# A change to a kernel

A Trainium2 kernel in raw Bass. Each change is traced through the code before it is run; then its result is given, and at the end why.

## The inputs

From the reference program:

~~~python
D_MODEL = 2048
BATCH = 1
SEQ = 256
DEPTH = 1
PLE_DIM = 256
R_HEADS = 16
R_HEAD = 64
R_WIDTH = R_HEADS * R_HEAD
DECAY_LORA = 64
AAA_LORA = 64
GATE_LORA = 160
R_GN_EPS = 64e-5
RWKV_COLS = 3 * R_WIDTH + DECAY_LORA + AAA_LORA + GATE_LORA
M_HEADS = 8
M_QK = 64
M_V = 128
M_WIDTH = M_HEADS * M_V
CONV_K = 4
CHUNK = 128
M_NORM_EPS = 1e-6
MLSTM_COLS = 2 * M_HEADS * M_QK + 2 * M_WIDTH + 2 * M_HEADS
GATE_COLS = 2 * D_MODEL
IN_COLS = RWKV_COLS + MLSTM_COLS + GATE_COLS
N_GROUPS = 4
EXPERTS_PER_GROUP = 8
N_EXPERTS = N_GROUPS * EXPERTS_PER_GROUP
TOP_K = 2
D_EXPERT = 512
MOE_BLOCK = 128
LN_EPS = 1e-5
ALPHA = (2 * DEPTH) ** 0.25
BETA = (8 * DEPTH) ** -0.25
F32 = jnp.float32
DEPTH_2 = 2
CHUNK_2 = 64
N_LEFT_CHUNKS = 8
BAND = (N_LEFT_CHUNKS + 1) * CHUNK_2
A_HEADS = 16
A_HEAD_DIM = 64
A_WIDTH = A_HEADS * A_HEAD_DIM
MAX_REL = 128
N_REL = 2 * MAX_REL + 1
S5_WIDTH = D_MODEL // 2
S5_GROUP = 16
S5_GROUPS = S5_WIDTH // S5_GROUP
S5_STATE = 64
DT_MIN = 0.001
def setup_inputs(seed=0):
    out = dict(first_inputs(seed))
    for name, value in second_inputs(seed + 1).items():
        if name != "x":
            out[name + "_2"] = value
    return out
def setup_inputs(seed=0):
    import zlib
    import numpy as np
    out = dict(_drawn_inputs(seed))
    spreads = {}
    factors = {'w_w2': 8.0,
     'a0': 8.0,
     'w_a2': 3.093,
     'k_k': 8.0,
     'k_a': 8.0,
     'r_k': 4.726,
     'lnx_w': 8.0,
     'lnx_b': 8.0,
     'conv_b': 8.0,
     'i_bias': 55.023,
     'f_bias': 34.712,
     'mh_w': 8.0,
     'b_gate': 8.0,
     'ln1_b': 4.366,
     'b_rg': 8.0,
     'b_re': 8.0,
     'ln2_b': 4.585,
     'norm_even_g_2': 6.531,
     'rel_bias_2': 4.551,
     's5_lambda_re_2': 64.0,
     's5_lambda_im_2': 58.488,
     's5_log_dt_2': 61.32,
     's5_b_re_2': 64.0,
     's5_b_im_2': 64.0,
     's5_c_re_2': 64.0,
     's5_c_im_2': 64.0,
     'w_glu_2': 4.812,
     'b_glu_2': 64.0,
     'norm_odd_g_2': 2.888}
    for name, (base, spread) in spreads.items():
        noise = np.random.default_rng([zlib.crc32(name.encode()), seed]).standard_normal(out[name].shape)
        drawn = base * np.exp(spread * noise) if base else spread * noise
        out[name] = __import__('jax').numpy.asarray(drawn.astype(out[name].dtype))
    for name, factor in factors.items():
        out[name] = (out[name] * factor).astype(out[name].dtype)
    return out
~~~

## The kernel

This version passes the check below. Parts that the changes do not touch are left out, as marked.

~~~python
import math
from itertools import chain
from contextlib import ExitStack
import concourse.bass as bass
from concourse import mybir
F32 = mybir.dt.float32
F32R = mybir.dt.float32r
ALU = mybir.AluOpType
ACT = mybir.ActivationFunctionType
AX = mybir.AxisListType
CAP = 64
LORA = ("w_w2", "w_a2", "w_g2")
# ... lines 13 to 19 left out
        self.known = known
# ... lines 21 to 27 left out
class Engine:
# ... lines 29 to 34 left out
        self.at = None
# ... lines 36 to 38 left out
    def wait_ge(self, *events):
        for event in events:
            if event is None or event not in self.counts.known and not self.counts.last:
                continue
            name, value = self.counts.known[event]
            if self.had.get(name, 0) < value:
                self.e.wait_ge(self.counts.sem(name), value)
                self.had[name] = value
    def then_inc(self, ins, event=None):
        self.n += 1
        ins.then_inc(self.counts.sem(self.raised), 1)
        self.at = (self.raised, self.n)
# ... lines 51 to 53 left out
    def names(self, event):
        self.counts.made[event] = self.at
    def ordered(self):
        if self.at is not None and self.had.get(self.at[0], 0) < self.at[1]:
            self.e.wait_ge(self.counts.sem(self.at[0]), self.at[1])
            self.had[self.at[0]] = self.at[1]
    def load(self, event, pairs):
        name = f"landed_{event[0]}"
        for out, in_ in pairs:
            self.e.dma_start(out, in_).then_inc(self.counts.sem(name), 16)
        self.loaded[name] = self.loaded.get(name, 0) + 16 * len(pairs)
        self.counts.made[event] = (name, self.loaded[name])
    def meet(self, k):
        self.counts.made["meet", self.name, k] = self.at
        for o in ("pe", "dve", "act", "pool"):
            if o != self.name and self.counts.known.get(("meet", o, k)):
                self.wait_ge(("meet", o, k))
class Ring:
    def __init__(self, psum, places):
        self.psum = psum
# ... lines 74 to 78 left out
class Tensor(Engine):
# ... lines 80 to 82 left out
        self.stream = stream
        self.ident = ident
        self.uses = 0
    def take(self, *key, of=(0, 1, 2, 3)):
        r = self.ring
        n = self.uses
        i = min(of, key=lambda k: -1 if r.last[k] is None else r.last[k])
        if r.last[i] is not None:
            self.wait_ge(("free", self.stream.tag, r.last[i]))
        r.last[i] = n
        self.uses += 1
        r.made[key] = (n, i)
        return r.of(i)
    def then_inc(self, ins, event=None):
        self.counts.made["summed", self.stream.tag, event] = len(self.stream.made)
        return super().then_inc(ins, event)
    def names(self, event):
        self.counts.made["summed", self.stream.tag, event] = len(self.stream.made)
        super().names(event)
    def mm(self, o, l, r, start, stop, event=None):
        ins = self.e.matmul(o, l, r, start=start, stop=stop, skip_group_check=True)
        if event is not None:
            self.then_inc(ins, event)
    def tr(self, o, i, event=None):
        k = i.shape[0]
        ins = self.e.transpose(o, i, self.ident[0:k, 0:k])
        if event is not None:
            self.then_inc(ins, event)
    def piece(self, name, e, r0, kt, c0, n, rows=128, halved="dve"):
# ... lines 112 to 115 left out
        if w.known and w.known[j] != spec:
            raise ValueError("the order of the pieces changed")
        self.wait_ge(("halved" if halved else "landed", w.tag, j))
        return j, *w.views(j, spec)
class Stream:
    def __init__(self, tag, bufs, known, look, turn):
# ... lines 122 to 127 stand in the diff
        self.halves = {}
        h = 0
        for j, spec in enumerate(known):
# ... lines 131 to 135 left out
        return next((j for j, spec in enumerate(self.known) if spec[0] == name), 0)
# ... lines 137 to 147 left out
class Work(Engine):
# ... lines 149 to 151 left out
        self.stream = stream
        self.split_n = 0
        self.limit = stream.turn
    def split_to(self, j):
        w = self.stream
        while self.split_n < min(j, len(w.known), self.limit):
# ... lines 158 to 166 left out
            if self.name == "act":
                self.wait_ge(("landed", w.tag, i), before is not None and ("used", w.tag, before) or None)
                self.activation(hi, src, ACT.Copy, event=("hi", w.tag, i))
            else:
                self.wait_ge(("hi", w.tag, i), before is not None and ("used", w.tag, before) or None)
# ... lines 172 to 176 left out
    def bank(self, *key):
        return self.ring.of(self.ring.places.get(key, (0, 0))[1])
    def free(self, *key):
        self.counts.made["free", self.stream.tag, self.ring.places.get(key, (0, 0))[0]] = self.at
    def put(self, ins, event=None):
# ... lines 182 to 185 left out
    def activation(self, o, i, f, bias=None, scale=1.0, event=None):
        self.ordered()
        if bias is None:
            self.put(self.e.activation(o, i, f, scale=scale), event)
        else:
            self.put(self.e.activation(o, i, f, bias=bias, scale=scale), event)
    def copy(self, o, i, scale=1.0, event=None):
        self.activation(o, i, ACT.Copy, scale=scale, event=event)
class Vector(Work):
    def __init__(self, e, counts, ring, stream):
        super().__init__(e, "dve", counts, ring, stream)
    def copy(self, o, i, scale=None, event=None):
        self.ordered()
        if scale is None:
            self.put(self.e.tensor_copy(o, i), event)
        else:
            self.put(self.e.tensor_scalar(o, i, scale, None, ALU.mult), event)
    def rcp(self, o, i, event=None):
        self.ordered()
        self.put(self.e.reciprocal(o, i), event)
    def mset(self, o, value, event=None):
        self.ordered()
        self.put(self.e.memset(o, value), event)
    def tt(self, o, a, b, op, event=None):
        self.ordered()
        self.put(self.e.tensor_tensor(o, a, b, op), event)
    def ts(self, o, a, s1, s2, o1, o2=None, event=None):
        self.ordered()
        if o2 is None:
            self.put(self.e.tensor_scalar(o, a, s1, None, o1), event)
        else:
            self.put(self.e.tensor_scalar(o, a, s1, s2, o1, o2), event)
    def stt(self, o, a, s, b, o1, o2, event=None):
        self.ordered()
        self.put(self.e.scalar_tensor_tensor(out=o, in0=a, scalar=s, in1=b, op0=o1, op1=o2), event)
    def red(self, o, i, op, event=None):
        self.ordered()
        self.put(self.e.tensor_reduce(o, i, AX.X, op), event)
    def scan(self, o, d0, d1, init, o0, o1, event=None):
        self.ordered()
        self.put(self.e.tensor_tensor_scan(o, d0, d1, init, o0, o1), event)
    def bn_stats(self, o, i, event=None):
        self.ordered()
        self.put(self.e.bn_stats(o, i), event)
    def bn_aggr(self, o, i, event=None):
        self.ordered()
        self.put(self.e.bn_aggr(o, i), event)
class Pool(Work):
    def __init__(self, e, counts, ring, stream):
        super().__init__(e, "pool", counts, ring, stream)
    def memset(self, o, value, event=None):
        self.ordered()
        self.put(self.e.memset(o, value), event)
    def asel(self, o, i, op, fill, base, pattern, cm, event=None):
# ... lines 240 to 242 left out
    def tt(self, o, a, b, op, event=None):
        self.ordered()
        self.put(self.e.tensor_tensor(o, a, b, op), event)
    def ts(self, o, a, s1, op, event=None):
        self.ordered()
        self.put(self.e.tensor_scalar(o, a, s1, None, op), event)
    def copy(self, o, i, event=None):
        self.ordered()
        self.put(self.e.tensor_copy(o, i), event)
def build(nc, I, out, plan=None, last=False):
    with ExitStack() as ctx:
# ... lines 254 to 256 left out
        psum = ctx.enter_context(nc.psum_tensor("psum", [128, 4096], F32))
        names = [0]
        top = [0]
        def at(o, n, dt=F32):
            names[0] += 1
            assert o + n <= TOT, o + n
            return nc.alloc_sbuf_tensor_at(f"t{names[0]}", [128, n], dt, offset=base + 4 * o)[:, :]
        def alloc(n, dt=F32):
            o = top[0]
            top[0] = o + n + -n % 8
            return at(o, n, dt)
# ... lines 268 to 278 left out
        stream = Stream("s", bufs(6, 3), plan.get("s", []), 2, plan.get("turn", 0))
        ring = Ring(psum, plan.get("ring", {}))
        ident, shiftd, carry, ucent, tri_inc, tri_str = [alloc(128) for _ in range(6)]
        invm_at = top[0]
# ... lines 283 to 285 left out
        cmask, ones, cols, fl = alloc(128), alloc(128), alloc(4), alloc(4)
# ... lines 287 to 290 left out
        xT_at = top[0]
# ... lines 292 to 340 left out
        top[0] = invm_at + 640
        cw = alloc(40).rearrange("p (j k) -> p j k", j=5)
        gb = alloc(4)
        colz = alloc(48).rearrange("p (b k h) -> p b k h", b=2, k=3)
# ... lines 345 to 350 stand in the diff
        vhm = vm.rearrange("p b (h n) -> p b h n", n=128)
        hh = hm.rearrange("p b (h n) -> p b h n", n=128)
        ymT = [at(o, 2048, F32R).rearrange("p (k t) -> p k t", t=256) for o in (yr_at + 4096, mark0 + 16960)]
# ... lines 354 to 371 left out
        slots = [alloc(2048) for _ in range(6)] + [at(xT_at + 2048 * k, 2048) for k in range(4)]
# ... lines 373 to 375 left out
        pT = fm(2)
        sel_ = [alloc(512, F32R).rearrange("p (b s) -> p b s", b=2) for _ in range(2)]
# ... lines 378 to 388 stand in the diff
            wide = [(name, ex, q) for q in range(4) for name in ("w_gate", "w_up") if ex < 32]
# ... lines 390 to 397 stand in the diff
        rsg, rhb, rhT = tm(512), tm(512), fm_r(4)
        markh = mark0
        hT_ = xT
        hTe = at(xT_at, 4096).rearrange("p (k t) -> p k t", t=256)
        top[0] = xT_at + 4096
        uT, zb, qTe, kTe, za = [fm(8) for _ in range(5)]
        vve = tm(1024)
        yT = uT
        s5_at = top[0]
# ... lines 407 to 412 left out
        BT = alloc(1024).rearrange("p (z i c) -> p z i c", z=2, i=4)
        phases, MM = [[[alloc(1024).rearrange("p (i t) -> p i t", i=4) for _ in range(2)] for _ in range(2)]
# ... lines 415 to 427 stand in the diff
        pre = alloc(1536).rearrange("p (j t) -> p j t", j=12)
# ... lines 429 to 449 left out
        def two(v, n):
            return v.unsqueeze(1).broadcast_to([128, 2, n])
# ... lines 452 to 455 left out
        def tensor_program(e):
            pe = Tensor(e, counts, ring, stream, ident)
            def turn_columns(key, src, j, *after, of=(0, 1, 2, 3)):
                v = pe.take(key, j, of=of).rearrange("p (b k t) -> p b k t", b=2, k=4)
                pe.wait_ge(*after)
                for b in range(2):
                    for k in range(4):
                        pe.tr(v[:, b, k, :], src[:, b, 512 * j + 128 * k:512 * j + 128 * k + 128],
                              event=(key, j) if b == 1 and k == 3 else None)
# ... lines 465 to 525 left out
            def some(work, n):
                for _ in range(n):
                    next(work, None)
# ... lines 529 to 557 left out
            def rwkv():
                two_of = (2, 3)
                rest = chain(pieces_b("ml.qk", xT, 16, "w_in", 3360, 1024, of=(0, 1), halves="pool"),
# ... lines 561 to 599 left out
                def take(*key, of=(1, 2, 3)):
                    return pe.take(*key, of=of)
# ... lines 602 to 724 left out
                def take(*key):
                    return pe.take(*key, of=(2, 3))
# ... lines 727 to 788 left out
            def route(of):
                ps = pe.take("mo.route", of=of)
                pe.wait_ge(("mo.wr",), ("landed.route",))
# ... lines 792 to 810 left out
            def slot(name, ex, q):
                i = place[name, ex, q]
                pe.wait_ge(("landed.w", i))
# ... lines 814 to 898 left out
            def beyond():
# ... lines 900 to 909 left out
                p.wait_ge(("re.xc", 0), ("re.xc", 1))
# ... lines 911 to 930 left out
            def native_b(key, xt, wn, c0, ncols, of):
                for ci in range(ncols // 512):
                    ps = pe.take(key, ci, of=of).rearrange("p (m t) -> p m t", m=4)
                    n_k = xt.shape[1]
                    for g0 in range(0, n_k, 2):
                        j, w, _ = pe.piece(wn, None, 128 * g0, 2, c0 + 512 * ci, 512, halved=False)
                        for m in range(4):
                            for k in range(2):
                                pe.mm(ps[:, m, :], w[:, k, 128 * m:128 * m + 128], xt[:, g0 + k, :],
                                      g0 + k == 0 and m % 2 == 0, g0 + k == n_k - 1,
                                      event=("used", "s", j) if m == 3 and k == 1 else None)
                        if g0 == n_k - 2:
                            pe.names((key, ci))
                        yield
            def native_a(key, xt, wn, c0, ncols, of):
                for ci in range(ncols // 512):
                    ps = half(pe.take(key, ci, of=of))
                    n_k = xt.shape[1]
                    for g0 in range(0, n_k, 2):
                        j, w, _ = pe.piece(wn, None, 128 * g0, 2, c0 + 512 * ci, 512, halved=False)
                        for b in range(2):
                            for k in range(2):
                                pe.mm(ps[:, b, :], xt[:, g0 + k, 128 * b:128 * b + 128], w[:, k, :], g0 + k == 0,
                                      g0 + k == n_k - 1, event=("used", "s", j) if b == 1 and k == 1 else None)
                        if g0 == n_k - 2:
                            pe.names((key, ci))
# ... lines 957 to 967 stand in the diff
                             native_b("ev.zb", hTe, "w_in_even_2", 5120, 1024, (0, 1)),
                             native_b("s5.glu", yT, "w_glu_2", 0, 1024, (0, 1)))
# ... lines 970 to 1040 left out
            def odd():
                queries = pieces_b("od.q", hT_, 16, "w_in_odd_2", 0, 2048, of=(0, 1))
                for j, part in enumerate(((0,), (0, 1), (1, 2), (2, 3, 3))):
# ... lines 1044 to 1049 left out
                    for i in part:
                        pe.wait_ge(("od.hT", i))
# ... lines 1052 to 1123 left out
            pe.wait_ge(("landed.p",))
# ... lines 1125 to 1133 left out
            for j, part in enumerate(((0,), (0, 1), (1, 2), (2, 3, 3))):
# ... lines 1135 to 1137 left out
                for i in part:
                    pe.wait_ge(("l1.Tc", i))
# ... lines 1140 to 1155 left out
                beyond()
                pe.wait_ge(("re.end", "dve"), ("re.end", "act"))
# ... lines 1158 to 1172 stand in the diff
        def vector_program(e):
            v = Vector(e, counts, ring, stream)
# ... lines 1175 to 1184 left out
            def head_norm(y, tmp_, s, nh_, n, eps, key, *after):
# ... lines 1186 to 1201 left out
                v.wait_ge((key + ".std",))
# ... lines 1203 to 1210 left out
            def rwkv():
                def pb(k):
                    return two(par[k], 1024)
                v.wait_ge(("landed.par",))
# ... lines 1215 to 1256 left out
            def rwkv_half(b, hg, ending):
# ... lines 1258 to 1294 left out
                for l in range(1, 6):
# ... lines 1296 to 1301 left out
                    elif l == 4:
                        v.ahead_of(*K("rw.mv"))
                        v.wait_ge(K("rw.mv"))
# ... lines 1305 to 1359 left out
                def end():
                    vb = v_[:, b, 512 * hg:512 * hg + 512].rearrange("p (a h n) -> p a h n", a=2, n=64)
                    cs = slice(512 * hg, 512 * hg + 512)
                    v.wait_ge(("rw.std", b, hg))
# ... lines 1364 to 1366 left out
                    v.wait_ge(("landed.ln", b, hg))
# ... lines 1368 to 1372 left out
            def gate_rows():
                ps = v.bank("ml.if")
                v.wait_ge(("ml.if",), ("landed.if",))
# ... lines 1376 to 1379 left out
            def mlstm():
# ... lines 1381 to 1475 left out
                v.wait_ge(("landed.ml",))
                v.tt(hm, hm, two(mhw, 1024), ALU.mult)
                v.more(1)
                for ci in range(2):
                    cs = slice(512 * ci, 512 * ci + 512)
# ... lines 1481 to 1485 left out
            def add_and_sum(key, ci, alpha=1.0):
                v.ahead_of(key, ci)
                cs = slice(512 * ci, 512 * ci + 512)
# ... lines 1489 to 1493 left out
            mv = lst[:, 48:52].rearrange("p (b k) -> p b k", b=2)
            mean, var = mv[:, :, 0], mv[:, :, 1]
            spread, stdev, inv = lst[:, 52:54], lst[:, 54:56], lst[:, 56:58]
# ... lines 1497 to 1499 left out
            def root_mean_square(key, halves=0):
# ... lines 1501 to 1503 left out
                v.ts(spread, spread, 1e-6, None, ALU.add, event=(key + ".var",))
                v.split_to(halves)
                v.wait_ge((key + ".std",))
                v.rcp(inv, stdev)
# ... lines 1508 to 1531 stand in the diff
                v.ts(spread, var, 1e-5, None, ALU.add, event=("l1.var",))
                v.split_to(first + 1)
                v.wait_ge(("l1.std",))
                v.rcp(inv, stdev)
                v.wait_ge(("landed.l1",))
                for j, (mid, end) in enumerate(((2, 2), (3, 4), (5, 6), (7, 8))):
                    cs = slice(512 * j, 512 * j + 512)
                    for b in range(2):
                        xc = x[:, b, cs]
# ... lines 1541 to 1628 left out
            def select(g):
                if g > 1:
                    v.wait_ge(("mo.xg", g - 2, 3))
# ... lines 1632 to 1637 left out
            def moe():
# ... lines 1639 to 1661 left out
                def scattered(ex):
                    for b in range(2):
                        for c in range(2):
                            a4 = acc[:, b, :].rearrange("p (h c n) -> p c h n", h=2, c=2)[:, c]
                            v.wait_ge(("mo.sc", ex, b, c))
                            v.tt(a4, a4, half(v.bank("mo.sc", ex, b, c)), ALU.add)
                            v.free("mo.sc", ex, b, c)
# ... lines 1669 to 1674 stand in the diff
                        crowded.append(e.value_load(flag, min_val=0, max_val=1))
                    if ex < 28 and ex % 4 == 0:
# ... lines 1677 to 1685 left out
            def beyond():
# ... lines 1687 to 1693 left out
                for ex in range(32):
# ... lines 1695 to 1707 left out
                    for ci in range(4):
                        cs = slice(512 * ci, 512 * ci + 512)
# ... lines 1710 to 1727 left out
            def softmax_norm(key, u, sc, mx, halves=0):
# ... lines 1729 to 1731 left out
                for b in range(2):
# ... lines 1733 to 1735 left out
                    v.tt(parts[b], parts[b], mx[:, 2, b, :].unsqueeze(2).broadcast_to([128, 4, n]), ALU.mult,
                         event=(key + ".norm", u) if b else None)
# ... lines 1738 to 1743 stand in the diff
                    s4 = scs[u % 2].rearrange("p (h x) -> p h x", h=4)
                    v.wait_ge(("ev.s", u, 1), ("landed.bw",))
# ... lines 1746 to 1916 left out
            def odd():
                v.ahead_of("od.f")
                v.wait_ge(("od.f",), ("landed.bf",))
# ... lines 1920 to 1981 left out
            for ci, c in enumerate(range(0, 3360, 512)):
# ... lines 1983 to 1986 left out
                v.wait_ge(("ur.shift", ci), ("landed.mu",))
# ... lines 1988 to 2017 left out
            v.wait_ge(("landed.x2",))
            for ci in range(4):
# ... lines 2020 to 2022 left out
                if ci == 2:
                    v.wait_ge(("pl.T",))
# ... lines 2025 to 2030 left out
            for c in range(4):
                cs = slice(512 * c, 512 * c + 512)
# ... lines 2033 to 2049 left out
                v.wait_ge(("re.end", "pe"), ("re.end", "act"))
            v.had = {}
# ... lines 2052 to 2063 stand in the diff
            root_mean_square("r2", first + 1)
            for b in range(2):
                v.ts(diag[b], ident, inv[:, b:b + 1], None, ALU.mult, event=("r2.diag", b))
# ... lines 2067 to 2078 left out
            v.wait_ge(("landed.r3",))
            for ci in range(4):
                cs = slice(512 * ci, 512 * ci + 512)
# ... lines 2082 to 2084 left out
        def scalar_program(e):
# ... lines 2086 to 2095 left out
            def std(key, o, i, *n):
                a.wait_ge((key + ".var", *n))
                a.activation(o, i, ACT.Sqrt, event=(key + ".std", *n))
# ... lines 2099 to 2105 left out
            def rwkv():
# ... lines 2107 to 2116 left out
                for c in range(2):
                    cs = slice(512 * c, 512 * c + 512)
# ... lines 2119 to 2173 left out
            def mlstm():
                def gate(c):
                    for m in range(4):
# ... lines 2177 to 2179 left out
                        a.activation(mixT[:, 4 * c + m, :], a.bank("mi.gr", c)[:, 256 * m:256 * m + 256], ACT.Sigmoid,
                                     bias=bg[:, 4 * c + m:4 * c + m + 1], event=("mi.gr.s", c) if m == 3 else None)
                    a.free("mi.gr", c)
                log_sigmoid("ml", R[2], 8)
                a.wait_ge(("landed.if",))
                for j in range(8):
                    a.activation(qc[:, j, :], qk[j // 4][:, j % 4, :], ACT.Identity, bias=cw[:, 4, j:j + 1],
                                 scale=cw[:, 3, j:j + 1], event=("ml.tap",))
# ... lines 2188 to 2235 left out
            def moe():
                def gathered(g, kq):
                    a.wait_ge(("mo.xg", g, kq))
                    if g > 1:
                        a.wait_ge(("mo.gu", 4 * g - 5))
# ... lines 2241 to 2243 left out
                def gates_and_ups(ex):
                    a.wait_ge(("mo.gu", ex))
# ... lines 2246 to 2277 left out
            def beyond():
# ... lines 2279 to 2285 left out
                for ex in range(32):
# ... lines 2287 to 2293 left out
                    r.wait_ge(("re.T", ex))
# ... lines 2295 to 2298 left out
            def even():
                a.wait_ge(("landed.s5",))
# ... lines 2301 to 2306 left out
                def leave(key, o, ci, scale=1.0, tokens=False):
                    ps = a.bank(key, ci)
                    a.wait_ge((key, ci))
                    a.activation(o, half(ps) if tokens else ps.rearrange("p (m t) -> p m t", m=4), ACT.Copy, scale=scale,
                                 event=(key + ".c", ci))
                    a.free(key, ci)
                def gate(key, dst, ci):
# ... lines 2314 to 2321 stand in the diff
                    if j:
                        a.wait_ge(("s5.gelu", j - 1))
                        a.activation(gz, gz, ACT.Tanh, scale=math.sqrt(2 / math.pi), event=("s5.tanh", j - 1))
                    if j < 2:
                        leave("ev.q", qTe[:, c4, :], ci, scale=0.125)
# ... lines 2327 to 2379 left out
            def odd():
# ... lines 2381 to 2394 left out
                for u in range(4):
# ... lines 2396 to 2400 left out
                    if u > 1:
                        a.wait_ge(("od.oT", u - 2))
# ... lines 2403 to 2426 left out
            for c in range(4):
                for m in range(4):
# ... lines 2429 to 2431 left out
                    a.activation(gated[c][:, m, :], a.bank("mi.gm", c)[:, 256 * m:256 * m + 256], ACT.Sigmoid,
                                 bias=bg[:, 16 + 4 * c + m:17 + 4 * c + m], event=("mi.gm.s", c) if m == 3 else None)
# ... lines 2434 to 2438 left out
            for ci in range(4):
                a.ahead_of("mi.o", ci)
                if ci == 0:
                    a.wait_ge(("landed.route",))
# ... lines 2443 to 2464 left out
            a.stage("even")
            a.activation(lst[:, 63:64], ones[:, 0:1], ACT.Sqrt)
# ... lines 2467 to 2479 stand in the diff
            a.stage("odd")
            a.split_to(stream.first("w_in_odd_2") + 2)
            a.activation(lst[:, 63:64], ones[:, 0:1], ACT.Sqrt)
            std("r2", lst[:, 54:56], lst[:, 52:54])
            first = stream.first("w_in_odd_2")
            for j, end in enumerate((3, 4, 6, 8)):
                a.split_to(first + end)
                a.wait_ge(("od.T", j))
                for k in range(4 * j, 4 * j + 4):
                    a.activation(hT_[0][:, k, :], a.bank("od.T", j)[:, 256 * (k % 4):256 * (k % 4) + 256], ACT.Identity,
                                 bias=cols[:, 2:3], scale=gains[1][:, k:k + 1], event=("od.Th", k // 2))
# ... lines 2491 to 2495 left out
            for ci in range(4):
                cs = slice(512 * ci, 512 * ci + 512)
                a.wait_ge(("out.h", ci))
                a.load(("landed.out", ci), [(whole[:, :, cs], hn[:, :, cs])])
            a.wait_ge(("landed.out", 3))
        def pool_program(e):
# ... lines 2502 to 2519 left out
            for l in range(6):
                b = 1 << l
                g.memset(pairs, 0.0)
                mv = pairs.rearrange("p (n h r) -> p n h r", h=2, r=b)[:, :, 1, :]
# ... lines 2524 to 2539 left out
            def along(name):
                return I[name][0].partition_broadcast(128)
# ... lines 2542 to 2548 left out
            for b in range(2):
                for hg in range(2):
                    for l in range(6):
# ... lines 2552 to 2558 left out
                        if l == 3:
# ... lines 2560 to 2563 left out
                            g.load(("landed.ln", b, hg), [(lnx[:, k, :], I[n][0, 512 * hg:512 * hg + 512].partition_broadcast(128))
                                                          for k, n in enumerate(("lnx_w", "lnx_b"))])
            g.ahead_of("ml.if")
            g.stage("mlstm")
            g.wait_ge(("rw.out",))
# ... lines 2569 to 2575 stand in the diff
            g.load(("landed.route",), [(wr[:, :, 0:4], I["w_rg"][0].rearrange("(k p) n -> p k n", p=128)),
                                       (wr[:, :, 4:36], I["w_re"][0].rearrange("(k p) n -> p k n", p=128)),
                                       (br[0:1, 0:4], I["b_rg"]), (br[0:1, 4:36], I["b_re"])])
            g.load(("landed.p",), [(pt, I["p"][0, 0].rearrange("(b p) d -> p b d", p=128))])
# ... lines 2580 to 2584 left out
            g.meet(7)
            g.load(("landed.s5",), [(lr, I["s5_lr"]), (li, I["s5_li"]),
                                    (ld[0:64, :], I["s5_ld"][0].partition_broadcast(64)),
                                    (ld[64:128, :], I["s5_ld"][1].partition_broadcast(64)),
                                    (bre, I["s5_bre"]), (bim, I["s5_bim"]), (cre, I["s5_cre"]), (cim, I["s5_cim"]),
# ... lines 2590 to 2595 stand in the diff
                g.tt(o[0], o[0], t, ALU.subtract, event=p_)
                g.tt(o[1], a[0], b[1], ALU.mult)
# ... lines 2598 to 2623 left out
            def make_phases(j, *after):
# ... lines 2625 to 2627 left out
                steps = [z[:, j4, :].unsqueeze(3).broadcast_to([128, 4, 8, 32]) for z in far]
                g.wait_ge(*after)
                product(o, None, ("s5.phases", j), steps, near,
                        scratch.rearrange("p (i a t) -> p i a t", i=4, a=8))
            make_phases(0)
# ... lines 2633 to 2638 stand in the diff
            g.wait_ge(("od.s", 3, 1))
            g.load(("landed.r3",), [(rwt, I["final_norm_g_2"].partition_broadcast(128))])
        def sync_program(e):
            s = Engine(e, "sp", counts)
            def pieces(w, first, end):
                for j in range(first, min(end, len(w.known))):
                    name, ex, r0, kt, c0, n, rows_, halved = w.known[j]
                    m = None if name in ROWS else I[name][0] if ex is None else I[name][0, ex]
                    if name in ROWS:
                        view = I[name].rearrange("p (k n) -> p k n", k=kt)
                    elif name in LORA:
                        view = m[r0:r0 + rows_, :].rearrange("p (k n) -> p k n", k=2)
                    elif name in ("w_gate", "w_up"):
                        view = m.rearrange("(p j) n -> p j n", j=16)[:, r0 // 128:r0 // 128 + kt, :]
                    else:
                        view = m[r0:r0 + 128 * kt, c0:c0 + n].rearrange("(k p) n -> p k n", p=128)
                    i = j - len(w.raw)
                    if i >= 0:
                        s.wait_ge(("halved" if w.known[i][7] else "used", w.tag, i))
                    name_ = f"landed_{w.tag}{j % len(w.raw)}"
                    e.dma_start(w.slot(j, w.known[j]), view).then_inc(counts.sem(name_), 16)
                    counts.made["landed", w.tag, j] = (name_, 16 * (j // len(w.raw) + 1))
# ... lines 2661 to 2670 stand in the diff
                if i > 9:
                    s.wait_ge(("used.w", i - 10))
                elif i > 5:
# ... lines 2674 to 2680 stand in the diff
            for j in range(4):
                s.load((f"landed.in{j}",), [(x[:, :, 512 * j:512 * j + 512], whole[:, :, 512 * j:512 * j + 512])])
                pieces(stream, j, j + 1)
            pieces(stream, 4, gate + 8)
            for i in range(6):
                quarter(i)
# ... lines 2687 to 2692 stand in the diff
                pieces(rest_stream, 0, len(rest_stream.known))
# ... lines 2694 to 2700 stand in the diff
                sync_program(e)
            @block.tensor
# ... lines 2703 to 2719 left out
def kernel(**inputs):
# ... lines 2721 to 2732 left out
    a["s5_ld"] = np.ascontiguousarray(np.asarray(inputs["s5_log_dt_2"])[0].reshape(32, 2).T)
    for k, n in (("s5_bre", "s5_b_re_2"), ("s5_bim", "s5_b_im_2")):
        a[k] = np.ascontiguousarray(np.asarray(inputs[n])[0].reshape(32, 128, 16).transpose(1, 0, 2))
    for k, n in (("s5_cre", "s5_c_re_2"), ("s5_cim", "s5_c_im_2")):
        a[k] = np.ascontiguousarray(
# ... lines 2738 to 2743 stand in the diff
    for k, n, c in (("w_if", "w_in", 5408), ("w_f", "w_in_odd_2", 8192)):
        a[k] = np.ascontiguousarray(np.asarray(inputs[n])[0, :, c:c + 16].reshape(16, 128, 16).transpose(1, 0, 2)
                                    .reshape(128, 256))
# ... lines 2747 to 2750 left out
    for turn in range(3):
# ... lines 2752 to 2758 left out
~~~

## The check

Each version is built for the chip and then run in the instruction-level simulator with its race detector on. The run must end, and the outputs must be finite and agree with the reference within bounds. A version can fail by a data race, a semaphore race, a deadlock, NaN or inf, wrong values, a read of memory that it has not written, or a refusal by the build. The simulator fills memory that was never written with NaN and refuses most reads of bytes that still belong to an earlier tile.

## Change 1, to the kernel above

~~~diff
--- before.py
+++ after.py
@@ -122,6 +122,7 @@
         self.tag = tag
         self.turn = turn
         self.raw, self.hi, self.lo = bufs
+        self.raw = [self.raw[(k - turn) % len(self.raw)] for k in range(len(self.raw))]
         self.known = known
         self.made = []
         self.look = look
@@ -345,6 +346,8 @@
         sm2 = alloc(8 * 16).rearrange("p (k b h) -> p k b h", k=8, b=2)
         bg = alloc(32)
         gains = [at(invm_at + 768 + 16 * k, 16) for k in range(2)]
+        l2c = at(invm_at + 800, 32).rearrange("p (k j) -> p k j", k=2)
+        l2g = at(invm_at + 832, 32).rearrange("p (k j) -> p k j", k=2)
         diag = [shiftd, carry]
         assert top[0] <= invm_at + 896
         R = [rw[0:8, k, :] for k in range(8)]
@@ -378,11 +381,11 @@
         hs = [alloc(256).rearrange("p (f s) -> p f s", f=4) for _ in range(2)]
         sgm = at(gs_at, 256).rearrange("p (f s) -> p f s", f=4)
         top[0] = 0
+        xg = [alloc(4096).rearrange("p (j s) -> p j s", j=16) for _ in range(2)]
         yb = [alloc(1024) for _ in range(2)]
         selT = [alloc(256).rearrange("p (b s) -> p b s", b=2) for _ in range(4)]
         selw = [alloc(256).rearrange("p (b s) -> p b s", b=2) for _ in range(2)]
         gu = alloc(512)
-        xg = [alloc(4096).rearrange("p (j s) -> p j s", j=16) for _ in range(2)]
         assert top[0] == 12288
         loads = []
         for ex in range(33):
@@ -390,8 +393,6 @@
             down = [("w_down", ex - 1, q) for q in range(4) if ex]
             loads += down + wide if ex == 31 else wide + down
         place = {key: i for i, key in enumerate(loads)}
-        loads += [("ln2_w", 0, 0), ("ln2_b", 0, 0)]
-        l2w, l2b = [slots[(len(loads) - 2 + k) % 10] for k in range(2)]
         top[0] = free_from
         rest_stream = Stream("r", bufs(2, 1), plan.get("r", []), 0, 1 << 20)
         rest_ring = Ring(psum, plan.get("rest_ring", {}))
@@ -415,13 +416,14 @@
                       for _ in range(2)]
         Z1, Z2 = [alloc(1024).rearrange("p (i t) -> p i t", i=4) for _ in range(2)]
         gz = alloc(256)
-        squares = [at(xT_at + 4096 + 1024 * k, 1024) for k in range(2)]
-        spread_row = at(xT_at + 6144, 256)
+        squares = [at(xT_at + 4096 + 1024 * k, 1024).rearrange("p (k t) -> p k t", k=4) for k in range(4)]
+        spread_row = gz
         few = [at(6144 + 1024 * k, 1024).rearrange("p (i t) -> p i t", i=32) for k in range(2)]
         far = [at(bre_at + 3072 + 256 * k, 256).rearrange("p (i t) -> p i t", i=32) for k in range(2)]
         scratch = at(bre_at, 1024)
         bw = at(8192, 4096).rearrange("p (h x) -> p h x", h=16)
         top[0] = s5_at
+        l2w, l2b = [at(s5_at + 2048 * k, 2048) for k in range(2)]
         oT = fm(16)
         oTr = fm_r(16)
         scs = [alloc(1536) for _ in range(2)]
@@ -957,11 +959,24 @@
                         yield
             def even():
                 first = native_b("ev.u", hTe, "w_in_even_2", 3072, 1024, (1, 2))
-                for k in range(8):
-                    pe.wait_ge(("ev.hT", 2 * k + 1))
-                    some(first, 1)
+                turn_columns("ev.T", x, 0, ("l2.x", 0), of=(0, 3))
+                for j in range(4):
+                    if j < 3:
+                        turn_columns("ev.T", x, j + 1, ("l2.x", j + 1), of=(0, 3))
+                    for i in (2 * j, 2 * j + 1):
+                        pe.wait_ge(("ev.hT", 2 * i + 1))
+                        some(first, 1)
+                ps = pe.take("r1.sum", of=(0, 3))
+                pe.wait_ge(("r1.squares",))
+                pe.mm(ps[:, 0:256], ones[:, 0:128], squares[0][:, 0, :], True, True, event=("r1.sum",))
                 some(first, 8)
-                rest = chain(native_b("ev.q", hTe, "w_in_even_2", 0, 1024, (0, 1)),
+                def queries():
+                    work = native_b("ev.q", hTe, "w_in_even_2", 0, 1024, (0, 1))
+                    for i in range(16):
+                        if i < 8:
+                            pe.wait_ge(("ev.hTn", i // 2))
+                        yield next(work)
+                rest = chain(queries(),
                              native_b("ev.k", hTe, "w_in_even_2", 1024, 1024, (0, 1)),
                              native_a("ev.v", hTe, "w_in_even_2", 2048, 1024, (0, 1)),
                              native_b("ev.za", hTe, "w_in_even_2", 4096, 1024, (0, 1)),
@@ -1158,15 +1173,6 @@
             pe.had = {}
             pe.meet(7)
             pe.stage("even")
-            total = pe.take("r1.sum", of=(0,))
-            for j in range(5):
-                if j < 4:
-                    turn_columns("ev.T", x, j, ("l2.x", j), of=(1, 2, 3))
-                if j:
-                    pe.wait_ge(("r1.square", j - 1))
-                    for k in range(4):
-                        pe.mm(total[:, 0:256], ones[:, 0:128], squares[(j - 1) % 2][:, 256 * k:256 * k + 256],
-                              j == 1 and k == 0, j == 4 and k == 3, event=("r1.sum", j - 1) if k == 3 else None)
             even()
             pe.stage("odd")
             odd()
@@ -1508,24 +1514,47 @@
             def second_norm():
                 aggregate()
                 v.ts(spread, var, 1e-5, None, ALU.add, event=("l2.var",))
-                first = place["w_down", 31, 3] + 1
-                v.wait_ge(("l2.std",), ("landed.w", first), ("landed.w", first + 1))
+                v.wait_ge(("l2.std",))
                 v.rcp(inv, stdev)
-                for ci in range(4):
-                    cs = slice(512 * ci, 512 * ci + 512)
+                def centred(j):
                     for b in range(2):
-                        xc = x[:, b, cs]
-                        v.stt(xc, xc, mv[:, b, 0:1], l2w[:, cs], ALU.subtract, ALU.mult)
-                        v.stt(xc, xc, inv[:, b:b + 1], l2b[:, cs], ALU.mult, ALU.add, event=("l2.x", ci) if b else None)
-            def scaled_tokens():
-                v.wait_ge(("r1.sum", 3))
+                        xc = x[:, b, 512 * j:512 * j + 512]
+                        v.ts(xc, xc, mv[:, b, 0:1], inv[:, b:b + 1], ALU.subtract, ALU.mult,
+                             event=("l2.x", j) if b else None)
+                def gained(j):
+                    ps = v.bank("ev.T", j).rearrange("p (b k t) -> p k b t", b=2, k=4)
+                    v.wait_ge(("ev.T", j))
+                    for k in range(4):
+                        i = 4 * j + k
+                        if k == 3:
+                            v.wait_ge(("r1.square", j))
+                        v.ts(hTe[:, i, :].rearrange("p (b t) -> p b t", b=2), ps[:, k], l2g[:, 0, i:i + 1],
+                             l2g[:, 1, i:i + 1], ALU.mult, ALU.add, event=("ev.hT", i))
+                    v.free("ev.T", j)
+                centred(0)
+                centred(1)
+                v.wait_ge(("meet", "pe", 7), ("meet", "act", 7), ("meet", "pool", 7))
+                for j in range(4):
+                    gained(j)
+                    if j < 2:
+                        centred(j + 2)
+            def token_scales():
+                v.wait_ge(("r1.sum",))
                 v.ts(spread_row, v.bank("r1.sum")[:, 0:256], 1.0 / 2048, 1e-6, ALU.mult, ALU.add, event=("r1.var",))
                 v.free("r1.sum")
-                v.wait_ge(("r1.std",), ("ev.Tc", 3), ("landed.gains",))
+                v.wait_ge(("r1.std",))
                 v.rcp(spread_row, spread_row)
-                for k in range(16):
-                    v.stt(hTe[:, k, :], hTe[:, k, :], gains[0][:, k:k + 1], spread_row, ALU.mult, ALU.mult,
-                          event=("ev.hT", k))
+            def over_tokens(n):
+                return spread_row.unsqueeze(1).broadcast_to([128, n, 256])
+            def states_in(ci):
+                v.wait_ge(("ev.u", ci))
+                v.tt(uT[:, 4 * ci:4 * ci + 4, :], v.bank("ev.u", ci).rearrange("p (m t) -> p m t", m=4), over_tokens(4),
+                     ALU.mult, event=("ev.u.c", ci))
+                v.free("ev.u", ci)
+            def scaled_tokens(g4):
+                v.wait_ge(("used", "s", stream.turn + 9 + 2 * g4))
+                h4 = hTe[:, 4 * g4:4 * g4 + 4, :]
+                v.tt(h4, h4, over_tokens(4), ALU.mult, event=("ev.hTn", g4))
             def first_norm():
                 first = stream.first("w_pg")
                 aggregate()
@@ -1669,6 +1698,9 @@
                             if ex == 31:
                                 for h in range(2):
                                     sums(v, 24 * b, 2 * c + h, b, 1024 * h + 512 * c)
+                v.wait_ge(("landed.gains",))
+                for k in range(2):
+                    v.tt(l2g[:, k, :], l2c[:, k, :], gains[0], ALU.mult)
                 for ex in range(34):
                     if ex == 16:
                         v.wait_ge(("mo.flagged",))
@@ -1738,6 +1770,11 @@
                     v.more(halves)
             def even():
                 s5_setup()
+                token_scales()
+                states_in(0)
+                for g4 in range(4):
+                    scaled_tokens(g4)
+                states_in(1)
                 s5()
                 def scores(u):
                     pp = (v.bank("ev.s", u, 0), v.bank("ev.s", u, 1))
@@ -2052,12 +2089,11 @@
             v.names(("meet", "dve", 7))
             v.stage("even")
             second_norm()
-            v.wait_ge(("meet", "pe", 7), ("meet", "act", 7), ("meet", "pool", 7))
             for z in pads:
                 v.mset(z, 0.0)
-            scaled_tokens()
             even()
             for ci in range(4):
+                v.wait_ge(("l2.rest", ci))
                 add_and_sum("ev.out", ci)
             v.stage("odd")
             first = stream.first("w_in_odd_2")
@@ -2314,8 +2350,7 @@
                     a.wait_ge((key, ci))
                     a.activation(dst[:, 4 * ci:4 * ci + 4, :], a.bank(key, ci).rearrange("p (m t) -> p m t", m=4),
                                  ACT.Sigmoid, event=(key + "s", ci))
-                for ci in range(2):
-                    leave("ev.u", uT[:, 4 * ci:4 * ci + 4, :], ci)
+                std("r1", spread_row, spread_row)
                 for j in range(9):
                     ci = j % 2
                     c4 = slice(4 * ci, 4 * ci + 4)
@@ -2467,13 +2502,12 @@
             a.meet(7)
             std("l2", lst[:, 54:56], lst[:, 52:54])
             for j in range(4):
-                ps = a.bank("ev.T", j).rearrange("p (b k t) -> p b k t", b=2, k=4)
-                a.wait_ge(("ev.T", j), j > 1 and ("r1.sum", j - 2) or None)
-                a.activation(squares[j % 2].rearrange("p (k b t) -> p b k t", k=4, b=2), ps, ACT.Square,
-                             event=("r1.square", j))
-                a.copy(hTe[:, 4 * j:4 * j + 4, :].rearrange("p k (b t) -> p b k t", b=2), ps, event=("ev.Tc", j))
-                a.free("ev.T", j)
-            std("r1", spread_row, spread_row)
+                ps = a.bank("ev.T", j).rearrange("p (b k t) -> p k b t", b=2, k=4)
+                a.wait_ge(("ev.T", j))
+                for k in range(4):
+                    i = 4 * j + k
+                    a.activation(squares[j][:, k, :].rearrange("p (b t) -> p b t", b=2), ps[:, k], ACT.Square,
+                                 bias=l2c[:, 1, i:i + 1], scale=l2c[:, 0, i:i + 1], event=("r1.square", j))
             even()
             for ci in range(4):
                 a.ahead_of("ev.out", ci)
@@ -2569,7 +2603,7 @@
             g.load(("landed.ml",), [(mhw, along("mh_w"))])
             selector(selm, ("ml.sel",))
             g.wait_ge(("mi.lo", 3))
-            g.load(("landed.gains",), [(gains[0], I["g_even"]), (gains[1], I["g_odd"])])
+            g.load(("landed.gains",), [(gains[0], I["g_even"]), (gains[1], I["g_odd"]), (l2c, I["ln2_c"])])
             g.load(("landed.bf",), [(bf[0:16, 0:1], I["b_forget_2"].rearrange("o h -> h o"))])
             g.load(("landed.x2",), [(x, I["x"][0].rearrange("(b p) d -> p b d", p=128))])
             g.load(("landed.l1",), [(lnw, along("ln1_w")), (lnb, along("ln1_b"))])
@@ -2590,6 +2624,11 @@
                                     (dsk, I["s5_dd"]), (bgl, I["bglu"])])
             g.load(("landed.bw",), [(bw, I["bias_windows"])])
             g.stage("even")
+            for j in range(1, 4):
+                g.wait_ge(("r1.square", j))
+                g.tt(squares[0], squares[0], squares[j], ALU.add)
+            g.tt(squares[0][:, 0:2], squares[0][:, 0:2], squares[0][:, 2:4], ALU.add)
+            g.tt(squares[0][:, 0], squares[0][:, 0], squares[0][:, 1], ALU.add, event=("r1.squares",))
             def product(o, p_, q_, a, b, t):
                 g.tt(o[0], a[0], b[0], ALU.mult)
                 g.tt(t, a[1], b[1], ALU.mult)
@@ -2633,6 +2672,13 @@
             make_phases(1)
             for j in range(6):
                 make_phases(j + 2, ("s5.phased", j))
+            g.wait_ge(("ev.oT", 3), ("ev.oT", 5))
+            g.load(("landed.l2",), [(l2w, along("ln2_w")), (l2b, along("ln2_b"))])
+            g.wait_ge(("landed.l2",))
+            for ci in range(4):
+                cs = slice(512 * ci, 512 * ci + 512)
+                g.tt(x[:, :, cs], x[:, :, cs], two(l2w[:, cs], 512), ALU.mult)
+                g.tt(x[:, :, cs], x[:, :, cs], two(l2b[:, cs], 512), ALU.add, event=("l2.rest", ci))
             g.stage("odd")
             g.wait_ge(("ev.oT", 3), ("ev.oT", 5))
             selector(selo, ("od.sel",))
@@ -2661,10 +2707,8 @@
             gate = stream.first("w_pg")
             def quarter(i):
                 name, ex, q = loads[i]
-                m = I[name][0, ex] if name in ("w_gate", "w_up", "w_down") else None
-                if m is None:
-                    view = I[name][0].partition_broadcast(128)
-                elif name == "w_down":
+                m = I[name][0, ex]
+                if name == "w_down":
                     view = m[128 * q:128 * q + 128, :]
                 else:
                     view = m.rearrange("(p j) n -> p j n", j=16)[:, 4 * q:4 * q + 4, :]
@@ -2674,7 +2718,7 @@
                     s.wait_ge(("used", "s", gate + 27 + 2 * (i - 6)))
                 else:
                     s.wait_ge(("mi.lo", 3))
-                to = slots[i % 10] if name in ("w_down", "ln2_w", "ln2_b") else slots[i % 10].rearrange("p (k n) -> p k n", k=4)
+                to = slots[i % 10] if name == "w_down" else slots[i % 10].rearrange("p (k n) -> p k n", k=4)
                 e.dma_start(to, view).then_inc(counts.sem(f"landed_w{i % 10}"), 16)
                 counts.made["landed.w", i] = (f"landed_w{i % 10}", 16 * (i // 10 + 1))
             whole = I["x"][0].rearrange("(b p) d -> p b d", p=128)
@@ -2687,6 +2731,10 @@
                 pieces(stream, gate + 8 + 4 * i, min(gate + 12 + 4 * i, stream.turn) if i < 5 else stream.turn)
             for i in range(6, len(loads)):
                 quarter(i)
+            s.wait_ge(("mo.gu", 27))
+            pieces(stream, stream.turn, stream.turn + 4)
+            s.wait_ge(("mo.gu", 31))
+            pieces(stream, stream.turn + 4, stream.turn + 6)
             s.wait_ge(("mo.flagged",))
             with e.If(e.value_load(flag, min_val=0, max_val=1) > 0):
                 s.wait_ge(("mo.end", "act"), ("mo.end", "dve"), ("mo.end", "pe"))
@@ -2694,7 +2742,7 @@
                 s.wait_ge(("re.end", "pe"), ("re.end", "dve"), ("re.end", "act"))
             s.had = {}
             s.wait_ge(("mo.end", "act"), ("mo.end", "dve"), ("mo.end", "pe"))
-            pieces(stream, stream.turn, len(stream.known))
+            pieces(stream, stream.turn + 6, len(stream.known))
         with nc.Block() as block:
             @block.sync
             def _(e):
@@ -2738,6 +2786,7 @@
             np.asarray(inputs[n])[0].reshape(32, 2, 16, 64).transpose(1, 3, 0, 2).reshape(128, 32, 16))
     a["s5_dd"] = np.ascontiguousarray(np.asarray(inputs["s5_d_2"])[0].reshape(8, 128).T)
     a["bglu"] = np.ascontiguousarray(np.asarray(inputs["b_glu_2"])[0].reshape(8, 128).T)
+    a["ln2_c"] = np.ascontiguousarray(np.stack([np.asarray(inputs[n])[0].reshape(16, 128).T for n in ("ln2_w", "ln2_b")], 1))
     a["b_gate"] = np.ascontiguousarray(np.asarray(inputs["b_gate"])[0].reshape(32, 128).T)
     for k, n in (("g_even", "norm_even_g_2"), ("g_odd", "norm_odd_g_2")):
         a[k] = np.ascontiguousarray(np.asarray(inputs[n])[0].reshape(16, 128).T)
~~~

### Trace

1. Inventory, in diff order.
- `Stream`: `self.raw` is rotated by `turn`.
- Constants: `l2c` at `invm_at+800`, `l2g` at `invm_at+832`, 32 floats each.
- MoE layout: `xg` moves to 0..8192, the small tiles to 8192..12288.
- `loads`: the two ln2 entries go; `l2w`/`l2b` move to `s5_at`, 4096 floats.
- `squares` becomes four tiles at `xT_at+4096..8192`; `spread_row` becomes `gz`.
- PE: transposes in slots (0,3) interleaved with `ev.u` in (1,2), one `r1.sum`, and `queries()`.
- DVE: `centred`, `gained`, `token_scales`, `states_in`, `scaled_tokens`, the `l2g` products and waits on `l2.rest`.
- ACT: squares with a pointer scale and bias; `std("r1")` moves into `even`.
- Pool: loads `l2c`, sums the squares, applies ln2 to `x` late.
- SP: `quarter` simplified, six pieces issued early. Host: `ln2_c`.

2. Does the rotation keep the semaphores consistent? With six raw tiles, piece `turn` takes index `turn%6`, which is now original tile 0; `turn+5` takes tile 5. `landed_s{j%6}` and `16*(j//6+1)` use j alone and do not move. Reuse still waits for j-6 by the same modulus. For `rest_stream`, `(k - 2^20) % 2` equals k, so nothing moves. Closed.

3. What do the six early pieces overwrite? A native piece has 2*512 = 1024 floats, and 6 raw + 3 hi + 3 lo make 12288, the total asserted for the MoE overlay. The allocator lines are left out; if the raw tiles come first, tiles 0..3 are `xg[0]` (0..4096) and tiles 4,5 are the first half of `xg[1]`. The guard `("mo.gu", 4 * g - 5)` gives 3 for g=2, so a group has four experts. Group 6 (24..27) uses `xg[0]`, group 7 (28..31) `xg[1]`. `s.wait_ge(("mo.gu", 27))` precedes `turn..turn+3` and `("mo.gu", 31)` precedes `turn+4, turn+5`. These events follow the reading matmuls. The tiles `yb`, `selT`, `selw`, `gu` start at 8192, out of reach. Closed under that layout.

4. Entry into the MoE: `selT` now lies over 10240..11264, among hi/lo tiles, which PE reads later than raw tiles. Can it be written too early? Its writer and the tail of the first stream are left out, so this cannot be settled. `xg`, `yb` and `gu` hold products of later PE work, and the Trainium skill states that matmuls complete in program order.

5. Space of the constants: `top[0]` is 640, `cw` 40 gives 680, `gb` padded to 8 gives 688, `colz` gives 736, `sm2` gives 864, `bg` gives 896. So `gains` (768..800), `l2c` (800..832) and `l2g` (832..864) all lie in `sm2` and end where `bg` begins. The load stands behind `("mi.lo", 3)`, after the mLSTM that used `sm2`. No printed later line reads `sm2`.

6. Who orders `l2c` for ACT? DVE waits `("landed.gains",)` in `moe`, three DMAs and 48 counts, then forms `l2g`. DVE later raises `l2.x`, PE waits on it and raises `ev.T`, and ACT waits on that. The chain is complete. Both products have [128,16] operands.

7. The transpose loop by hand. `centred(0)` and `centred(1)` precede the meet wait; PE makes T0, T1 and waits `ev.hT 1`. `gained(0)` writes hT 0..3 and frees T0, then `centred(2)` follows. At j=1 PE needs T0 free and `l2.x 2`; both come without T2. At j=2 it needs T1 free and `l2.x 3`, available after `gained(1)`. At j=3 no transpose is issued and hT 13, 15 are awaited. Eight `some` calls cover the eight pieces of `ev.u 0`. `r1.sum` takes the oldest of slots 0 and 3, freed by `gained(2)`. No cycle here.

8. Do ACT and DVE collide on `ev.T`? A slot holds 1024 columns, two banks; `ps[:, k]` takes b=0 from one and b=1 from the other. ACT reads `ps[:, k]` for Square after `("ev.T", j)`. DVE reads the same banks after the same event, and waits for `("r1.square", j)` only at `if k == 3`. So for k=0..2 the two reads may overlap. The bytes are only read, so no value depends on their order, and the k=3 wait precedes `v.free`, so PE cannot overwrite under ACT. The Trainium skill does say that two engines reading one bank and quadrant at once collide on hardware, reads against reads included. Whether this check's detector counts a read pair is not shown. This remains open as the sharpest risk.

9. Squares: Square(w*x+b) gives the ln2 output squared. Pool waits `r1.square` 1, 2, 3 and adds; ACT is in order, so 3 covers tile 0 too, and for j=1 the tile 0 writes are earlier on ACT. Folding 4 to 2 to 1 leaves one [128,256] row block; the ones matmul with start and stop sums partitions. The scale 1/2048 and 1e-6 match the old formula. `uT` overlays squares 0 and 1, `zb` squares 2 and 3. `states_in(0)` writes after `r1.sum`, which follows `r1.squares`. Closed.

10. `spread_row` is now `gz`. Its last readers are `states_in(1)` and the `scaled_tokens` calls, all before `s5()` on DVE. ACT's Tanh on `gz` starts at j=1 after `s5.gelu 0`. The in-place `std` stands between `r1.var` and the DVE reciprocal. Closed.

11. Scaling `hTe` in place: `ev.u 1` uses pieces `turn+8..turn+15`, piece `turn+8+g` reading k=2g, 2g+1. `scaled_tokens(0)` waits `turn+9` for k 0..3, and `scaled_tokens(3)` waits `turn+15` for k 12..15. Exact. `queries()` waits `i // 2`: i=0 gives 0, i=7 gives 3; the later eight pieces need no wait. Its 16 yields equal two columns of eight pieces. The token scale is applied once to u and once to q, k, v, z. Algebra holds: hT = x*(w*g)+(b*g).

12. Can `s5_setup`, now before `token_scales`, wait for PE work behind `ev.q`? DVE frees `ev.u` and raises `ev.hTn` after it. The body and PE's s5 lines are left out, so no cycle can be shown. ACT's `std("r1")` follows its setup lines, so that side does not invert in print.

13. Late ln2: Pool waits `ev.oT` 3 and 5, loads `l2w`/`l2b` over `s5_at..+4096`, waits `landed.l2`, and updates `x` per column. DVE calls `s5()` before the attention, so the s5 data is spent. The same bytes are `oT`; its even-stage use is left out. `v.wait_ge(("l2.rest", ci))` precedes every `add_and_sum`, and `ev.T` reads of `x` are long over. Pool touches SBUF only. Closed as far as printed.

14. Removing the ln2 entries also removes their `landed.w` waits and the view branches; `loads` now holds only the three weight names, so `m = I[name][0, ex]` is always valid. `ln2_c` stacks to [128,2,16], matching `l2c`.

15. Weighing: no certain fault appears. The open items are the read pair on PSUM in step 8 and the hidden order in steps 4 and 12. The riskiest new writes, the early pieces into `xg`, are closed by `s.wait_ge(("mo.gu", 27))` and its partner at 31. The forecast is a pass, with a bank conflict as the main alternative.

Verdict before the run: it passes the check (chance of passing: 69 in 100).

### Result

The version failed with a data race.

~~~text
PsumBankConflict: PSUM bank conflict (core 0): DVE READ(psum) and the earlier Activation READ(psum) both use PSUM bank 0, partitions 0-31, and nothing orders them: the earlier instruction is Activation instruction #579 and engine DVE is only synchronized with Activation instructions through #578.
Prior Instruction I-43315 : ACT Activation wait:S[act_even]>=2 out=[dt.float32@t168_216_set:[[1024, 128], [1, 256]]] in=[dt.float32@psum_set:[[4096, 128], [512, 2], [1, 128]], dt.float32@t65_113_set+16:[[32, 128], [1, 1]], dt.float32@t65_113_set:[[32, 128], [1, 1]], 0] func=ActivationFunctionType.Square  update:S[act_even]++1
Current Instruction I-36074 : DVE TensorScalarPtr wait:S[dve_even]>=8 out=[dt.float32@t121_169_set:[[4096, 128], [1, 256]]] in=[dt.float32@psum_set:[[4096, 128], [512, 2], [1, 128]], dt.float32@t66_114_set:[[32, 128], [1, 1]], dt.float32@t66_114_set+16:[[32, 128], [1, 1]]] op0=AluOpType.mult reverse0=False op1=AluOpType.add reverse1=False apply_transpose=False is_tensor_scalar_addr=False is_scalar_tensor_tensor=False is_tensor_tensor_scan=False negate_second_output=False  update:S[dve_even]++1
~~~

## Trying a fix

Step 8 found this: Activation #579 is the k=0 Square, and DVE, synchronized through #578, reads PSUM bank 0 in `gained(0)`. All four k share two banks, so every DVE read needs ACT's last Square first; moving the wait ahead of the loop covers all j.

~~~diff
--- before.py
+++ after.py
@@ -1524,9 +1524,7 @@
                 def gained(j):
                     ps = v.bank("ev.T", j).rearrange("p (b k t) -> p k b t", b=2, k=4)
-                    v.wait_ge(("ev.T", j))
+                    v.wait_ge(("ev.T", j), ("r1.square", j))
                     for k in range(4):
                         i = 4 * j + k
-                        if k == 3:
-                            v.wait_ge(("r1.square", j))
                         v.ts(hTe[:, i, :].rearrange("p (b t) -> p b t", b=2), ps[:, k], l2g[:, 0, i:i + 1],
                              l2g[:, 1, i:i + 1], ALU.mult, ALU.add, event=("ev.hT", i))
~~~

`r1.square` of j names ACT's fourth Square, so each bank pair is read by ACT alone, then by DVE alone. ACT waits only for `ev.T`, which needs `l2.x` and slots freed by earlier `gained` calls, so no cycle arises. No space or count changes. `v.free` still follows both readers. The remaining risk is a second fault behind left-out lines: the early pieces, the `selT` overlay, the order of `s5_setup`, or the late load over `s5_at`. Chance of passing: 77 in 100.

The patched version passed the check.

The pass confirms that waiting for all four Squares of a `j` before DVE's first read of that tile closes the conflict, with no deadlock or second fault in this check; the patched version was not run on a chip. Some order between the two engines' reads is needed in this layout, since every `ps[:, k]` touches both banks. It gives up the overlap of the ACT and DVE reads of one tile. No other printed place needs the same mend.

## Why change 1 failed

The deciding rule, in the message and in the Trainium skill's PSUM page, is that two engines may not use one bank and quadrant unordered, reads included. Before the change ACT alone read each `ev.T` tile, for Square and then for `a.copy`, and DVE worked on the copy in `hTe`. The page measured error 1004 and mostly wrong data for overlapping ScalarE and VectorE reads, so a chip is exposed too (not run).

The trace in hindsight. Step 8 found the exact pair and called it the sharpest risk, yet it also reasoned: "The bytes are only read, so no value depends on their order". The PSUM page it cites says colliding readers mostly get wrong data, so the sentence is false. Its sentence "Whether this check's detector counts a read pair is not shown" was true before the run, since the stated check names data races but not bank conflicts. The page, however, counts reads against reads on the chip, which was reason enough to treat the pair as a fault.

Step 15's "no certain fault appears" follows from this error. The missing order is independent of timing: at k=0 neither engine waited for the other's read.

The sums of steps 3, 5 and 11 hold on recount.

To carry over. When a change moves one of two reads of a PSUM tile to another engine, list the banks of each instruction's access pattern and require an order between any two accesses to one bank and quadrant by different engines among TensorE, ScalarE and VectorE, even if both only read. If both engines end as readers, the writer that reuses the slot must be ordered after both, directly or through a chain of waits.
